# A change to a kernel

A Trainium2 kernel in raw Bass. Each change is traced through the code before it is run; then its result is given, and at the end why.

## The inputs

From the reference program:

~~~python
D_MODEL = 1024
BATCH = 1
SEQ = 256
DEPTH = 2
N_MEM = 256
HEAD_DIM = 64
EPS = 1e-6
MASK_VALUE = -1e9
LB_FLOOR = 1e-30
FOX_W = D_MODEL // 4
FOX_H = FOX_W // HEAD_DIM
FOX_BLOCK = 128
HG_W = D_MODEL // 4
HG_H = HG_W // HEAD_DIM
HG_K = HEAD_DIM
HG_V = HEAD_DIM
HG_CHUNK = 64
M2_W = D_MODEL // 2
M2_P = HEAD_DIM
M2_H = M2_W // M2_P
M2_G = 2
M2_N = 128
M2_CONV = 4
M2_CHUNK = 128
M2_CONV_CH = M2_W + 2 * M2_G * M2_N
D_MIX = FOX_W + HG_W + M2_W
IN_SPLITS = (FOX_W, FOX_W, FOX_W, FOX_H, HG_W, HG_W, HG_W, HG_W, M2_W, M2_CONV_CH, M2_H)
D_IN = 3 * FOX_W + FOX_H + 4 * HG_W + M2_W + M2_CONV_CH + M2_H
XA_H = 4
XA_D = D_MODEL // XA_H
D_FF = 128 * ((8 * D_MODEL // 3 + 127) // 128)
N_EXPERTS = 8
TOP_K = 2
MOE_BLOCK = 128
N_DENSE = (DEPTH + 1) // 2
N_MOE = DEPTH // 2
kernel_name = 'hybrid_fox_hgrn2_ssd_moe_trunk'
~~~

The reference program's inputs, by name, type and shape:

~~~text
x: float32 [1, 256, 1024]
mem: float32 [1, 256, 1024]
mix_norm_w: float32 [2, 1024]
w_in: float32 [2, 1024, 3340]
fox_f_bias: float32 [2, 4]
fox_norm_w: float32 [2, 256]
hg_lb_raw: float32 [2, 256]
hg_norm_w: float32 [2, 256]
m2_conv_w: float32 [2, 4, 1024]
m2_conv_b: float32 [2, 1024]
m2_dt_bias: float32 [2, 8]
m2_a_log: float32 [2, 8]
m2_d: float32 [2, 8]
m2_norm_w: float32 [2, 512]
w_out: float32 [2, 1024, 1024]
xa_norm_w: float32 [2, 1024]
xa_mem_norm_w: float32 [2, 1024]
xa_w_q: float32 [2, 1024, 1024]
xa_w_kv: float32 [2, 1024, 2048]
xa_w_o: float32 [2, 1024, 1024]
ffn_norm_w: float32 [2, 1024]
ffn_w1: float32 [1, 1024, 5632]
ffn_w2: float32 [1, 2816, 1024]
moe_router: float32 [1, 1024, 8]
moe_w1: float32 [1, 8, 1024, 5632]
moe_w2: float32 [1, 8, 2816, 1024]
final_norm_w: float32 [1024]
~~~

## The kernel

This version passes the check below. Parts that the changes do not touch are left out, as marked.

~~~python
from contextlib import ExitStack
import numpy as np
import concourse.bass as bass
from concourse import mybir
ALU = mybir.AluOpType
ACT = mybir.ActivationFunctionType
F32 = mybir.dt.float32
F32R = mybir.dt.float32r
U32 = mybir.dt.uint32
AX = mybir.AxisListType
P = 128
D = 1024
S = 256
NT = S // P
KT = D // P
# ... lines 16 to 18 left out
NE = 8
DH = 64
FOX_H, HG_H, M2_H = 4, 4, 8
EPS = 1e-6
# ... lines 23 to 29 left out
GATES = 256 + FOX_H + M2_H
RING = 4
XRING = 6
HRING = 3
# ... lines 34 to 38 left out
FFN_CHUNKS = W1_CHUNKS + W2_CHUNKS
PROJ = (("gate_small", "R"), ("hq_hf", "T"), ("fq_fk", "T"), ("fv_hi", "R"), ("xbc0", "T"), ("xbc1", "T"),
        ("z", "R"), ("xk0", "T"), ("xk1", "T"), ("xv0", "R"), ("out0", "R"), ("out1", "R"), ("xv1", "R"),
# ... lines 42 to 57 left out
for _name, _w in (("lb_raw", 4), ("router", KT * NE), ("final_w", D)):
    PCOL[_name] = (_n, _n + _w)
    _n += _w
NPAR = _n
# ... lines 62 to 68 stand in the diff
def constants():
# ... lines 70 to 79 stand in the diff
    masks = [r[:, None] == r[None, :]]
    for half in LEVELS:
        same = (r[:, None] // (2 * half)) == (r[None, :] // (2 * half))
        masks.append(same & ((r[:, None] // half) % 2 == 0) & ((r[None, :] // half) % 2 == 1))
    return np.stack(masks, axis=1).astype(np.uint32).reshape(P, -1)
def build(nc, x, mem, par, con, lvl, lin_w, ffn_w, out):
    groups = []
    for layer in range(DEPTH):
# ... lines 88 to 95 left out
    def chunk0(layer, name=None):
        base = layer * (LIN_CHUNKS + FFN_CHUNKS)
        return base + (LIN_CHUNKS if name is None else CIDX[name, 0])
    def last_chunk(layer, name):
        return layer * (LIN_CHUNKS + FFN_CHUNKS) + CIDX[name, 1]
    MOE0 = chunk0(1)
# ... lines 102 to 104 left out
    with ExitStack() as ctx:
        def sb(name, shape, dt=F32):
            return ctx.enter_context(nc.sbuf_tensor(name, shape, dt))[:]
        def sem(name):
            return ctx.enter_context(nc.semaphore(name))
# ... lines 110 to 126 left out
        kX = kvX[:, 0:2 * D].rearrange("p (k s) -> p k s", k=KT)
# ... lines 128 to 137 left out
        def carve(at, *shape):
            n = int(np.prod(shape))
            assert at + n <= ARENA, at + n
            v = arena[:, at:at + n]
            if len(shape) == 1:
                return v
            names = "abcd"[:len(shape)]
            return v.rearrange(f"p ({' '.join(names)}) -> p {' '.join(names)}",
                               **{c: s for c, s in zip(names[1:], shape[1:])})
        def const(name):
            return consts[:, CCOL[name][0]:CCOL[name][1]]
        def par_(name, layer=None):
# ... lines 150 to 171 left out
        Ql = carve(14368, 2, 2 * S)
        Kl = carve(15392, 2, 2 * S)
        ScT = carve(16416, FOX_H * NT, P)
        Mm = carve(8736, M2_H, 3 * P)
# ... lines 176 to 183 stand in the diff
        memrows = carve(8736, NT, D)
        qX = carve(0, KT, S)
        Px = carve(2048, 4 * NT, S)
        PTx = carve(11264, 4, 2, S)
        hTh, hTl = (over(name, at, NF * S).rearrange("p (f s) -> p f s", f=NF)
                    for name, at in (("hTh", 0), ("hTl", NF * S)))
# ... lines 190 to 194 left out
        xhTh, xhTl = (over(name, at, NF * P).rearrange("p (f s) -> p f s", f=NF)
                      for name, at in (("xhTh", 0), ("xhTl", NF * P)))
        xnh, xnl = (over(name, at, NT * D).rearrange("p (t d) -> p t d", t=NT)
                    for name, at in (("xnh", 2 * NF * P), ("xnl", 2 * NF * P + NT * D)))
# ... lines 199 to 208 left out
        X12, AX12, EX12, Z12, ZZ12, PO12, SP12, A12 = (
# ... lines 210 to 235 left out
        pb = ctx.enter_context(nc.psum_tensor("pb", [P, 8, 512], F32))[:]
# ... lines 237 to 255 left out
        ss_ready = sem("ss_ready")
# ... lines 257 to 286 left out
        hg_sel = sem("hg_sel")
        hg_wide = sem("hg_wide")
        hg_o = sem("hg_o")
        hg_ok = sem("hg_ok")
# ... lines 291 to 297 stand in the diff
        m2_y = sem("m2_y")
        q_half = sem("q_half")
        xa_lg = sem("xa_lg")
        xa_max = sem("xa_max")
        xa_p = sem("xa_p")
# ... lines 303 to 345 left out
        def projected(eng, name, layer):
            eng.wait_ge(w_used, last_chunk(layer, name) + 1)
# ... lines 348 to 400 left out
        def _(pool):
            pool.wait_ge(first_in, 32)
            roots = [0]
            def root(cols):
                pool.wait_ge(ss_ready, roots[0] + 1)
                roots[0] += 1
                ss, rs = (v.rearrange("p (t c) -> p t c", c=10)[:, :, cols] for v in (ssq, rstd))
# ... lines 408 to 410 left out
            def root_rows():
                pool.wait_ge(ss_ready, roots[0] + 1)
# ... lines 413 to 415 left out
            def exponents(layer, lv):
# ... lines 417 to 437 left out
                nc.gpsimd.tensor_tensor(e[:, :, 1, 64:P], c[:, :, 1, 64:P],
                                        c[:, :, 1, 63:64].to_broadcast([P, 2, 64]), ALU.add).then_inc(pool_c, 1)
                pool.wait_ge(pool_c, layer + 1)
                nc.gpsimd.tensor_tensor(e[:, :, 0, 0:64], e[:, :, 0, 0:64], end, ALU.add).then_inc(hg_d, 1)
            def root_tile(t):
                pool.wait_ge(ss_ready, roots[0] + 1)
# ... lines 444 to 463 left out
        def _(act):
            split, squares = [0], [0]
            def split_to(n):
                while split[0] <= min(n, MOE0 - 1):
                    m = split[0]
                    act.wait_ge(slot_loaded[m % RING], 16 * (m // RING + 1))
                    if m >= HRING:
                        act.wait_ge(w_used, m - HRING + 1)
                    c = slice(0, width(m))
                    nc.scalar.activation(whi[:, m % HRING, c], raw[:, m % RING, c], ACT.Copy).then_inc(hi_ready, 1)
                    split[0] += 1
            def after(name, layer):
                split_to(last_chunk(layer, name) + HRING)
# ... lines 477 to 489 left out
            def normalise_tile(t, root):
                act.wait_ge(rs_ready, root)
                nc.scalar.activation(xn[:, t, :], h[:, t, :], ACT.Copy, scale=rstd[:, t:t + 1]).then_inc(xn_act, 1)
            def turn_out(no, dst, w, parts=range(4)):
                for b in parts:
                    act.wait_ge(turned, no + b + 1)
                    for i in range(2):
                        k = 2 * b + i
                        ins = nc.scalar.activation(dst[:, k, :], pb[:, turn_bank(no, b), i * S:(i + 1) * S], ACT.Copy,
                                                   scale=w[:, k:k + 1])
                    ins.then_inc(xT_hi, 1)
            def turn_out_tile(layer, what, w, t, parts=range(4)):
                for b in parts:
                    act.wait_ge(turned, turn_no(layer, what) + 4 * t + b + 1)
                    for i in range(2):
                        k = 2 * b + i
                        ins = nc.scalar.activation(xTh[:, k, t * P:(t + 1) * P],
                                                   pb[:, tile_bank(what, t, b), i * P:(i + 1) * P], ACT.Copy,
                                                   scale=w[:, k:k + 1])
                    ins.then_inc(xT_hi, 1)
            def take(name, layer, *ops):
                after(name, layer)
                projected(act, name, layer)
                b = bank(name, layer)
                for dst, a, z, func, scale, one in ops:
                    src = pb[:, b:b + 2, a:z] if one is None else pb[:, b + one, a:z]
                    ins = nc.scalar.activation(dst, src, func, scale=scale)
                ins.then_inc(lin_act, 1)
            def first_chunk(p, c):
                act.wait_ge(x_loaded[c], 16 * (1 + p * NE * FFN_CHUNKS // XRING))
                act.wait_ge(w_used, moe_chunk(p) + c - HRING + 1)
                nc.scalar.activation(whi[:, (MOE0 + c) % HRING, :], xraw_slots[c], ACT.Copy).then_inc(hi_ready, 1)
            def cols(ap):
                return ap.rearrange("p a s -> p (a s)")
            def tiles(ap):
                return ap.rearrange("p (b a) s -> p b (a s)", b=2)
            for layer in range(DEPTH):
                mix_w, gate0 = par_("mix_w", layer), chunk0(layer, PROJ[0][0])
                if layer == 0:
                    act.wait_ge(lbx_ready, 1)
                    nc.scalar.activation(lbe, lbe, ACT.Exp).then_inc(lbx_ready, 1)
# ... lines 531 to 536 left out
                else:
# ... lines 538 to 542 left out
                    act.wait_ge(w_used, chunk0(0) + FFN_CHUNKS)
# ... lines 544 to 549 left out
                if layer == 0:
                    act.wait_ge(tables_in, 32)
                    nc.scalar.activation(router_parts[:, :, 0, :], par_("router").rearrange("p (k e) -> p k e", e=NE),
                                         ACT.Copy).then_inc(router_split, 1)
# ... lines 554 to 557 left out
                for dst, odd, at in ((Qf, 0, 64), (Qf, 1, 0), (Kf, 0, 96), (Kf, 1, 32)):
                    rows = slice(at, at + 32)
                    unit = const("ident")[rows, at:at + 1].unsqueeze(2).to_broadcast([32, FOX_H // 2, S])
                    ins = nc.scalar.activation(dst[rows, odd:FOX_H:2, :], unit, ACT.Copy)
# ... lines 562 to 564 left out
                nc.scalar.activation(aexp, par_("a_log", layer), ACT.Exp)
                nc.scalar.activation(EX12, AX12, ACT.Exp, scale=-1.0).then_inc(e12_ready, 1)
                act.wait_ge(lin_act, evac_count(("hq_hf", layer)))
                nc.scalar.activation(hr, cols(hfT), ACT.Exp, scale=-1.0).then_inc(hg_e, 1)
                after("fq_fk", layer)
                projected(act, "fq_fk", layer)
                for one, dst, scale in ((0, Qf, DH ** -0.5), (1, Kf, 1.0)):
                    src = pb[:, bank("fq_fk", layer) + one, :].rearrange("p (a s) -> p a s", a=FOX_H // 2)
                    for odd in range(2):
                        r = slice(DH * odd, DH * odd + DH)
                        ins = nc.scalar.activation(dst[r, odd:FOX_H:2, :], src[r], ACT.Copy, scale=scale)
                ins.then_inc(lin_act, 1)
                turn_out(turn_no(layer, "mem"), memTh, par_("mem_w", layer))
                split_to(last_chunk(layer, "fv_hi") + 1)
                act.wait_ge(fox_c, layer + 1)
                sums = pb[:, 4, :].rearrange("p (a s) -> p a s", a=FOX_H // 2)
                for dst, odd, at in ((Kf, 1, 0), (Qf, 1, 32), (Kf, 0, 64), (Qf, 0, 96)):
                    rows = slice(at, at + 32)
                    ins = nc.scalar.activation(dst[rows, odd:FOX_H:2, :], sums[rows], ACT.Copy)
                ins.then_inc(fox_rows, 1)
                take("fv_hi", layer, (vtok, 0, 512, ACT.Copy, 1.0, None))
# ... lines 586 to 588 left out
                for hd in range(FOX_H):
                    for t in range(NT):
                        a, z = (0, P) if t == 0 else (P, 3 * P)
                        i = t * FOX_H + hd
# ... lines 593 to 598 stand in the diff
                    for b in range(2):
                        ins = nc.scalar.activation(
                            xraw[:, 4 * i + 2 * b:4 * i + 2 * b + 2, 3:],
                            pb[:, bank(f"xbc{i}", layer) + b, :].rearrange("p (a s) -> p a s", a=2), ACT.Copy)
                    ins.then_inc(lin_act, 1)
                def last_tap(i):
                    cw, cb = par_("conv_w", layer), par_("conv_b", layer)
                    act.wait_ge(lin_act, evac_count((f"xbc{i}", layer)))
                    for c in range(4 * i, 4 * i + 4):
                        ins = nc.scalar.activation(xcv[:, c, :], xraw[:, c, 3:3 + S], ACT.Identity,
                                                   scale=cw[:, 4 * c + 3:4 * c + 4], bias=cb[:, c:c + 1])
# ... lines 610 to 614 left out
                split_to(chunk0(layer, "xbc1") + HRING)
                def select_wide(lv):
# ... lines 617 to 621 left out
                    for k in range(0, P, 2 * half):
                        ins = nc.scalar.activation(ScT[k:k + half, :, k + half:k + 2 * half],
                                                   scores[k:k + half, :, k + half:k + 2 * half], ACT.Copy)
                    ins.then_inc(hg_wide, 1)
                for lv in range(1, NL):
                    act.wait_ge(hg_d, layer * (NL - 1) + lv)
                    act.wait_ge(hg_qk, layer * NL + max(1, lv - 1))
                    nc.scalar.activation(El[:, (lv - 1) % 2, :], Dl[:, (lv - 1) % 2, :], ACT.Exp).then_inc(hg_x, 1)
# ... lines 630 to 633 left out
                    if lv - 2 in WIDE:
                        select_wide(lv - 2)
                select_wide(NL - 2)
                split_to(chunk0(layer, "z") + HRING)
# ... lines 638 to 652 stand in the diff
                turn_out(turn_no(layer, "mixed"), xTh, par_("out_w", layer), range(2, 4))
                after("out0", layer)
                after("out1", layer)
                mean_square(h)
                split_to(chunk0(layer, "xv1") + HRING)
                turn_out(turn_no(layer, "xa"), xTh, par_("xa_w", layer))
                take("xv1", layer, (vX[:, :, 512:1024], 0, 512, ACT.Copy, 1.0, None))
                def queries(i, c):
                    act.wait_ge(w_used, last_chunk(layer, f"xq{i}") + c)
                    k = 4 * i + 2 * c
                    nc.scalar.activation(qX[:, k:k + 2, :].rearrange("p a s -> p (a s)"),
                                         pb[:, bank(f"xq{i}", layer) + c, :], ACT.Copy,
                                         scale=256 ** -0.5).then_inc(lin_act if c else q_half, 1)
                def softmax_exp(hd):
                    act.wait_ge(xa_max, 4 * layer + hd + 1)
                    for t in range(NT):
                        n = 2 * hd + t
                        ins = nc.scalar.activation(Px[:, n, :], pb[:, 4 + hd, t * S:(t + 1) * S], ACT.Exp,
                                                   bias=nmax[:, n:n + 1], accum_out=rsum[:, n:n + 1])
                    ins.then_inc(xa_p, 1)
                def weights_turned(hd):
                    act.wait_ge(xa_pt, 4 * layer + hd + 1)
                    nc.scalar.activation(PTx[:, hd, :, :].rearrange("p m s -> p (m s)"), pb[:, 4 + hd, :],
                                         ACT.Copy).then_inc(xa_pta, 1)
                def outputs_hi(i):
                    act.wait_ge(xa_o, 4 * layer + 2 * i + 2)
                    nc.scalar.activation(xTh[:, 4 * i:4 * i + 4, :].rearrange("p (b a) s -> p b (a s)", a=2),
                                         pb[:, 4 + 2 * i:6 + 2 * i, :], ACT.Copy).then_inc(xa_oh, 1)
                queries(0, 0)
                split_to(last_chunk(layer, "xq1") - 1)
                queries(0, 1)
                split_to(last_chunk(layer, "xq1") + 1)
# ... lines 685 to 697 left out
                if layer == DEPTH - 1:
                    nc.scalar.activation(rank_before, const("before"), ACT.Copy)
                    nc.scalar.activation(rank_ones, const("ones"), ACT.Copy).then_inc(rank_tables, 1)
# ... lines 701 to 707 left out
                if layer == 0:
                    for j in range(NF // 2):
                        split_to(chunk0(0) + 2 * j + 1 + HRING)
                        act.wait_ge(w_used, chunk0(0) + 2 * j + 2)
# ... lines 712 to 714 left out
                        nc.scalar.activation(hTh[:, 2 * j:2 * j + 2, :], gated[:, j % 2, :, :],
                                             ACT.Copy).then_inc(hT_hi, 1)
                    split_to(chunk0(0) + FFN_CHUNKS - 3 + HRING)
            for t in range(NT):
# ... lines 719 to 722 left out
                nc.scalar.activation(xnh[:, t, :], xn[:, t, :], ACT.Copy).then_inc(xn_hi, 1)
            act.wait_ge(rt_cols, 1)
            nc.scalar.activation(lgT[0:2 * NE, :], pb[0:2 * NE, 0, 0:S], ACT.Copy).then_inc(rt_copied, 1)
# ... lines 726 to 728 left out
            nc.scalar.activation(ge, gd, ACT.Exp).then_inc(rt_e, 1)
            def experts(p):
# ... lines 731 to 739 left out
                def outputs_hi(expert):
                    act.wait_ge(w_used, expert * FFN_CHUNKS + MOE0)
                    nc.scalar.activation(yh.rearrange("p (a c) -> p a c", a=2), pb[:, 2:4, :],
                                         ACT.Copy).then_inc(y_hi, 1)
                def selections_turned(pair):
                    act.wait_ge(selT_psum, pair + 1)
                    nc.scalar.activation(selT.rearrange("p e s -> p (e s)"), pb[:, 6, :],
                                         ACT.Copy).then_inc(selT_ready, 1)
                def two_experts(pair, last):
                    for e in range(2):
                        expert = pair * 2 + (e + p * NE)
                        done = [HRING]
                        def split_experts(m):
                            while done[0] <= m and not (last and e * FFN_CHUNKS + done[0] >= 2 * FFN_CHUNKS):
                                c = e * FFN_CHUNKS + done[0]
                                at = pair * (2 * FFN_CHUNKS) + (moe_chunk(p) + c)
                                act.wait_ge(x_loaded[c % XRING], pair * (2 * FFN_CHUNKS // XRING * 16) + 16 * (
                                    c // XRING + 1 + p * NE * FFN_CHUNKS // XRING))
                                act.wait_ge(w_used, at - HRING + 1)
                                nc.scalar.activation(whi[:, (MOE0 + c) % HRING, :], xraw_slots[c % XRING],
                                                     ACT.Copy).then_inc(hi_ready, 1)
# ... lines 761 to 786 left out
                nc.scalar.activation(yh[:, 0:512], pb[:, 2, :], ACT.Copy).then_inc(last_hi, 1)
                act.wait_ge(w_used, (p + 1) * NE * FFN_CHUNKS + MOE0)
                nc.scalar.activation(yh[:, 512:D], pb[:, 3, :], ACT.Copy).then_inc(last_hi, 1)
                return more if p == 0 else None
            def hidden_hi(eng, j, expert):
                eng.wait_ge(hid_turned, expert * (NF // 2) + (j + 1))
                nc.scalar.activation(xhTh[:, 2 * j:2 * j + 2, :],
                                     pb[:, 4 + j % 2, 0:2 * P].rearrange("p (f s) -> p f s", f=2),
                                     ACT.Copy).then_inc(hT_hi, 1)
# ... lines 796 to 802 left out
        def _(pe):
            ident = const("ident")
            upto, after, before, ones = const("upto"), const("after"), const("before"), const("ones")
            ones_after = consts[:, CCOL["ones"][0]:CCOL["ones"][0] + 2 * P]
            upto_ones = consts[:, CCOL["upto"][0]:CCOL["upto"][0] + 2 * P]
# ... lines 808 to 852 left out
            def project(name, layer, act_in, chunks=(0, 1), norm=None):
                g = GI[name, layer]
                prev = groups[g - 2]
                if 0 in chunks and g >= 2 and prev[0] != "w1":
                    pe.wait_ge(lin_dve if by_dve(prev) else lin_act, evac_count(prev))
                b = bank(name, layer)
                for c in chunks:
                    n = layer * (LIN_CHUNKS + FFN_CHUNKS) + CIDX[name, c]
                    pe.wait_ge(lo_ready, n + 1)
                    if PROJ[PIDX[name]][1] == "T":
                        w = [part.rearrange("p (k m) -> p k m", k=KT) for part in parts(n)]
                        for i in range(2):
                            for k in range(KT):
                                if norm and c == 0 and i == 0:
                                    columns_ready(layer, norm, k)
                                mm = split_product(pb[:, b + c, i * S:(i + 1) * S],
                                                   [part[:, k, i * P:(i + 1) * P] for part in w],
                                                   [part[:, k, :] for part in act_in], k == 0, k == KT - 1)
                    else:
                        w = [part.rearrange("p (k m) -> p k m", k=KT // 2) for part in parts(n)]
                        for t in range(NT):
                            for kk in range(KT // 2):
                                k = c * (KT // 2) + kk
                                if norm and t == 0:
                                    columns_ready(layer, norm, k)
                                mm = split_product(pb[:, b + t, 0:width(n) // (KT // 2)],
                                                   [part[:, k, t * P:(t + 1) * P] for part in act_in],
                                                   [part[:, kk, :] for part in w], k == 0, k == KT - 1)
                    mm.then_inc(w_used, 1)
            X, M = (xTh, xTl), (memTh, memTl)
            for layer in range(DEPTH):
# ... lines 884 to 886 left out
                else:
# ... lines 888 to 893 left out
                    rows_product("gate_small", layer, X, 0, 1, norm="mix")
                    rows_product("gate_small", layer, X, 1, 1, norm="mix")
                project("hq_hf", layer, X)
                project("fq_fk", layer, X)
                pe.wait_ge(tables_in, 32)
                turn(turn_no(layer, "mem"), rows_no(layer, "mem"))
                project("fv_hi", layer, X, (0,))
                pe.wait_ge(fox_w, layer + 1)
                pe.wait_ge(xT_lo, turn_no(layer, "mem") + 1)
                for a in range(FOX_H // 2):
                    o = pb[:, 4, a * S:(a + 1) * S]
                    nc.tensor.matmul(o[:, 0:P], Wf[:, 0, a, :], upto, start=True, stop=True)
                    nc.tensor.matmul(o[:, P:S], Wf[:, 0, a, :], ones, start=True, stop=False)
                    mm = nc.tensor.matmul(o[:, P:S], Wf[:, 1, a, :], upto, start=False, stop=True)
                mm.then_inc(fox_c, 1)
                project("fv_hi", layer, X, (1,))
# ... lines 910 to 913 left out
                for hd in range(FOX_H):
                    b = pb[:, 4 + hd, 0:3 * P]
                    nc.tensor.matmul(b[:, 0:P], Qf[:, hd, 0:P], Kf[:, hd, 0:P], start=True, stop=False)
                    nc.tensor.matmul(b[:, 0:P], ident, const("neg"), start=False, stop=True)
                    nc.tensor.matmul(b[:, P:3 * P], Qf[:, hd, P:S], Kf[:, hd, :], start=True, stop=False)
                    mm = nc.tensor.matmul(b[:, 2 * P:3 * P], ident, const("neg"), start=False, stop=True)
                mm.then_inc(fox_lg, 1)
                project("xbc0", layer, X, (0,))
                pe.wait_ge(fox_p, layer + 1)
                for hd in range(FOX_H):
                    for i in range(3):
                        n = 3 * hd + i
# ... lines 926 to 934 stand in the diff
                    o = pb[:, 7, :].rearrange("p (t h d) -> p t h d", t=NT, h=FOX_H)
                    nc.tensor.matmul(o[:, 0, hd, :], PTf[:, hd, 0, :], v[:, 0, :], start=True, stop=True)
                    nc.tensor.matmul(o[:, 1, hd, :], PTf[:, hd, 1, :], v[:, 0, :], start=True, stop=False)
                    mm = nc.tensor.matmul(o[:, 1, hd, :], PTf[:, hd, 2, :], v[:, 1, :], start=False, stop=True)
                mm.then_inc(fox_o, 1)
                project("xbc1", layer, X, (1,))
                pe.wait_ge(fox_ok, layer + 1)
                for lv in range(NL):
# ... lines 943 to 951 left out
                    for hd in range(HG_H):
                        r = slice(DH * (hd % 2), DH * (hd % 2) + DH)
# ... lines 954 to 965 left out
                    if lv in (1, 3):
                        project("z", layer, X, ((lv - 1) // 2,))
                project("xk0", layer, M, (0,))
                pe.wait_ge(hg_sel, (layer + 1) * (MASKED + 1))
                pe.wait_ge(hg_wide, (layer + 1) * len(WIDE))
                for hd in range(HG_H):
                    v = vtok[:, :, 256 + hd * DH:256 + (hd + 1) * DH]
                    at = 4 * (hd % 2) + 2 * (hd // 2)
                    o = pb[:, 7, :].rearrange("p (t h d) -> p t h d", t=NT, h=HG_H)
                    nc.tensor.matmul(o[:, 0, hd, :], ScT[:, at, :], v[:, 0, :], start=True, stop=True)
                    nc.tensor.matmul(o[:, 1, hd, :], ScO[:, at // 2, :], v[:, 0, :], start=True, stop=False)
# ... lines 977 to 984 stand in the diff
                    nc.tensor.matmul(pb[:, 4 + g, S:S + P], B[:, P:S], C[:, P:S], start=True, stop=True)
                for t in range(NT):
# ... lines 987 to 1007 stand in the diff
                    o = slice(hd * DH, (hd + 1) * DH)
                    nc.tensor.matmul(pb[:, 4, o], Mm[:, hd, 0:P], xh[:, 0, :], start=True, stop=True)
                    nc.tensor.matmul(pb[:, 5, o], Mm[:, hd, P:2 * P], xh[:, 0, :], start=True, stop=False)
# ... lines 1011 to 1017 stand in the diff
                project("out0", layer, X, (1,), norm="mixed")
                project("out1", layer, X, (1,))
                project("xv1", layer, M)
                turn(turn_no(layer, "xa"), rows_no(layer, "xa"))
                project("xq0", layer, X, norm="xa")
                project("xq1", layer, X, (0,))
                def attend(hd):
# ... lines 1025 to 1028 left out
                    for t in range(NT):
                        for k in range(2):
                            mm = nc.tensor.matmul(pb[:, 4 + hd, t * S:(t + 1) * S],
                                                  qX[:, 2 * hd + k, t * P:(t + 1) * P], kX[:, 2 * hd + k, :],
# ... lines 1033 to 1067 left out
                rows_product("xo1", layer, X, 1, 0).then_inc(tile0_done, 1)
# ... lines 1069 to 1264 left out
        def _(dve):
            chain, split = [0], [0]
            V = nc.vector
            def link(ins):
                chain[0] += 1
                ins.then_inc(dve_c, 1)
                dve.wait_ge(dve_c, chain[0])
            def split_to(n):
                while split[0] <= min(n, MOE0 - 1):
                    m = split[0]
                    dve.wait_ge(hi_ready, m + 1)
                    c = slice(0, width(m))
                    V.tensor_tensor(wlo[:, m % RING, c], raw[:, m % RING, c], whi[:, m % HRING, c].bitcast(F32),
                                    ALU.subtract).then_inc(lo_ready, 1)
                    split[0] += 1
            def after(name, layer):
                split_to(last_chunk(layer, name) + HRING)
# ... lines 1282 to 1285 left out
            def rstd_of(src):
# ... lines 1287 to 1290 left out
                V.tensor_scalar(ssq[:, 0:NT], ssq[:, 0:NT], EPS, None, ALU.add).then_inc(ss_ready, 1)
# ... lines 1292 to 1326 left out
            def bc(ap, n):
                return ap.unsqueeze(2).to_broadcast([P, ap.shape[1], n])
# ... lines 1329 to 1332 left out
            def add_rows(name, layer, half):
                projected(dve, name, layer)
                b = bank(name, layer)
                for t in (1, 0):
                    hh = h[:, t, half * 512:(half + 1) * 512]
                    V.tensor_tensor(hh, hh, pb[:, b + t, :], ALU.add).then_inc(lin_dve if t == 0 else (
# ... lines 1339 to 1351 left out
            for layer in range(DEPTH):
# ... lines 1353 to 1370 left out
                else:
# ... lines 1372 to 1374 left out
                    V.tensor_scalar(ssq[:, 1:2], ssq[:, 1:2], EPS, None, ALU.add).then_inc(ss_ready, 1)
# ... lines 1376 to 1426 left out
                link(V.scalar_tensor_tensor(out=PO12, in0=PO12, scalar=1.0, in1=Z12, op0=ALU.add, op1=ALU.mult))
                link(V.tensor_scalar(X12, X12, 0.0, None, ALU.max))
                link(V.scalar_tensor_tensor(out=SP12, in0=PO12, scalar=2.0, in1=X12, op0=ALU.mult, op1=ALU.add))
                for t in range(NT):
                    V.tensor_scalar(A12[:, t, 0:4], SP12[:, t, 0:4], -1.0, None, ALU.mult)
                    ins = V.scalar_tensor_tensor(out=A12[:, t, 4:12], in0=SP12[:, t, 4:12], scalar=-1.0, in1=aexp,
# ... lines 1433 to 1435 left out
                for odd in range(2):
                    V.tensor_copy(Wf[:, :, :, 64 - 64 * odd], SP12[:, :, odd:FOX_H:2])
                    ins = V.tensor_copy(Wf[:, :, :, 96 - 64 * odd], A12[:, :, odd:FOX_H:2])
                ins.then_inc(fox_w, 1)
                after("fq_fk", layer)
# ... lines 1441 to 1443 left out
                link(V.tensor_scalar(hr, he, 1.0, None, ALU.add))
                link(V.reciprocal(hr, hr))
                for a in range(2):
                    i = 2 * layer + a
                    c = slice(a * S, (a + 1) * S)
                    V.scalar_tensor_tensor(out=hk[:, c], in0=he[:, c], scalar=lb1m[:, i:i + 1], in1=hr[:, c],
                                           op0=ALU.mult, op1=ALU.mult)
                    ins = V.tensor_scalar(hl[:, c], hr[:, c], lb1m[:, i:i + 1], lbfl[:, i:i + 1], ALU.mult, ALU.add)
# ... lines 1452 to 1455 left out
                hq = hqT.rearrange("p a s -> p (a s)")
                V.tensor_scalar(hq, hq, DH ** -0.5, None, ALU.mult)
                V.memset(ScT, 0.0).then_inc(hg_qk, 1)
                split_to(last_chunk(layer, "fv_hi") + 2)
# ... lines 1460 to 1465 stand in the diff
                                            op0=ALU.mult, op1=ALU.add))
                V.tensor_tensor_scan(hc, const("restart"), hl, 0.0, ALU.mult, ALU.add).then_inc(hg_scan, 1)
                dve.wait_ge(fox_pt, layer + 1)
                V.tensor_copy(PTf.rearrange("p h i q -> p (h i q)"),
# ... lines 1470 to 1472 left out
                split_to(chunk0(layer, "xbc1") + HRING)
                dve.wait_ge(fox_o, layer + 1)
                V.tensor_tensor(xn[:, :, 0:256].rearrange("p t (h d) -> p t h d", d=DH),
                                pb[:, 7, :].rearrange("p (t h d) -> p t h d", t=NT, h=FOX_H),
                                rinv.rearrange("p (t h) -> p t h", t=NT).unsqueeze(3).to_broadcast([P, NT, FOX_H, DH]),
# ... lines 1478 to 1488 left out
                def select(lv):
# ... lines 1490 to 1497 left out
                    else:
                        if n:
                            dve.wait_ge(hg_sel, n)
                        V.copy_predicated(ScT, lmask[:, lv, :].unsqueeze(1).to_broadcast([P, 8, P]),
                                          pb[:, b:b + 2, :].rearrange("p b (i q) -> p (b i) q", q=P)
                                          ).then_inc(hg_sel, 1)
                for lv in range(1, NL):
                    operands(lv)
                    if lv == 3:
                        convolve(1)
                    if lv - 1 < MASKED:
# ... lines 1509 to 1529 stand in the diff
                    V.tensor_tensor(xcd[:, t, :].rearrange("p (h d) -> p h d", d=DH), tokens, bc(SP12[:, t, 4:12], DH),
# ... lines 1531 to 1553 stand in the diff
                link(V.tensor_tensor(om, om, zs, ALU.mult))
                link(V.tensor_tensor(sqh, om, om, ALU.mult))
                link(V.tensor_reduce(ss[:, :, 8:10], sqh.rearrange("p t (h d) -> p t h d", d=256), AX.X, ALU.add))
                V.tensor_scalar(ss[:, :, 8:10], ss[:, :, 8:10], 1.0 / 256, EPS, ALU.mult, ALU.add).then_inc(ss_ready, 1)
                turn_out(turn_no(layer, "mixed"), xTh, xTl, par_("out_w", layer), range(2))
                root()
                for t in range(NT):
                    a = xn[:, t, 512:1024].rearrange("p (h d) -> p h d", d=256)
                    ins = V.tensor_tensor(a, a, bc(rs[:, t, 8:10], 256), ALU.mult)
                ins.then_inc(xn_ready, 1)
                after("xk1", layer)
                after("xv0", layer)
                turn_out(turn_no(layer, "mixed"), xTh, xTl, par_("out_w", layer), range(2, 4))
                split_to(chunk0(layer, "out0") + HRING)
                add_rows("out0", layer, 0)
                after("out0", layer)
# ... lines 1570 to 1572 left out
                after("out1", layer)
                split_to(chunk0(layer, "xv1") + HRING)
                turn_out(turn_no(layer, "xa"), xTh, xTl, par_("xa_w", layer))
                after("xv1", layer)
                def softmax_max(hd):
                    dve.wait_ge(xa_lg, 4 * layer + hd + 1)
                    V.tensor_reduce(nmax[:, 2 * hd:2 * hd + 2],
                                    pb[:, 4 + hd, :].rearrange("p (t m) -> p t m", t=NT), AX.X,
                                    ALU.max, negate=True).then_inc(xa_max, 1)
                def softmax_scale(hd):
                    c = slice(2 * hd, 2 * hd + 2)
                    dve.wait_ge(xa_p, 4 * layer + hd + 1)
                    link(V.reciprocal(rinv[:, c], rsum[:, c]))
                    V.tensor_tensor(Px[:, c, :], Px[:, c, :], bc(rinv[:, c], S), ALU.mult).then_inc(xa_pn, 1)
# ... lines 1587 to 1628 left out
                V.tensor_scalar(ssq[:, 0:1], ssq[:, 0:1], EPS, None, ALU.add).then_inc(ss_ready, 1)
# ... lines 1630 to 1634 left out
                V.scalar_tensor_tensor(out=ssq[:, 1:2], in0=ssq[:, 2:3], scalar=EPS, in1=ssq[:, 3:4], op0=ALU.add,
                                       op1=ALU.add).then_inc(ss_ready, 1)
# ... lines 1637 to 1643 left out
                if layer == 0:
# ... lines 1645 to 1661 left out
                    V.tensor_scalar(ssq[:, 0:1], ssq[:, 0:1], EPS, None, ALU.add).then_inc(ss_ready, 1)
                    normalise_tile(0)
                    dve.wait_ge(w_used, chunk0(0) + FFN_CHUNKS)
# ... lines 1665 to 1681 left out
            V.tensor_tensor(routed_r, oh, lg, ALU.add).then_inc(rt_sum, 1)
# ... lines 1683 to 1692 left out
                        ins = V.tensor_scalar(sel[:, t, e, :], const("iota"), pos[:, p, t, bass.ds(pair * 2 + e, 1)],
                                              None, ALU.is_equal)
# ... lines 1695 to 1724 left out
            def experts(p):
# ... lines 1726 to 1789 left out
                for half in range(2):
# ... lines 1791 to 1794 left out
                    for t in range(NT):
                        dve.wait_ge(last_spread, 4 * p + 2 * half + t + 1)
                        V.scalar_tensor_tensor(out=h[:, t, c], in0=pb[:, 4 + 2 * half + t, :],
                                               scalar=gates[:, t, NE:NE + 1], in1=h[:, t, c],
                                               op0=ALU.mult, op1=ALU.add).then_inc(last_added, 1)
# ... lines 1800 to 1812 left out
def kernel(**inputs):
# ... lines 1814 to 1821 left out
    for l in range(DEPTH):
        heads = np.concatenate([a["fox_norm_w"][l], a["hg_norm_w"][l], a["m2_norm_w"][l]])
# ... lines 1824 to 1873 left out
~~~

## The check

Each version is built for the chip and then run in the instruction-level simulator with its race detector on. The run must end, and the outputs must be finite and agree with the reference within bounds. A version can fail by a data race, a semaphore race, a deadlock, NaN or inf, wrong values, a read of memory that it has not written, or a refusal by the build. The simulator fills memory that was never written with NaN and refuses most reads of bytes that still belong to an earlier tile. The race detector takes semaphore waits and drains, with what follows from them, as order. Queue order serves between TensorE's matmuls and transposes, except in the row-tile case below; on another engine it does not order a compute instruction's write after an earlier compute instruction's read, whatever the distance. It also counts as data races, when nothing orders them, two engines on one PSUM bank and 32-partition quadrant, reads included; two matmuls from different row tiles of one tiling mode into one bank and quadrant; and two Pool instructions in which different Q7 cores both read or both write the same 16 partitions, the cores being counted from each operand's start partition. A wait on an engine's compute instruction covers its earlier compute instructions. Most reads of SBUF or PSUM bytes last written under another tensor's name are refused, padding included.

## Change 1, to the kernel above

~~~diff
--- before.py
+++ after.py
@@ -62,7 +62,7 @@
 CCOL = {}
 _n = 0
 for _name, _w in (("ident", P), ("minus_half", 20), ("neg", P), ("upto", P), ("ones", P), ("after", P), ("m2mask", 3 * P),
-                  ("before", P), ("restart", 2 * S), ("iota", P), ("pair", NE)):
+                  ("before", P), ("restart", 2 * S), ("iota", P), ("pair", NE), ("units", 3)):
     CCOL[_name] = (_n, _n + _w)
     _n += _w
 NCONST = _n
@@ -70,10 +70,12 @@
     r = np.arange(P)
     upto = (r[:, None] <= r[None, :]).astype(np.float32)
     one = np.ones((P, P), np.float32)
+    even, odd = (np.arange(P)[:, None] % 32 == 0) * 1.0, (np.arange(P)[:, None] % 32 == 1) * 1.0
     restart = np.broadcast_to((np.arange(2 * S) % 64 != 0).astype(np.float32), (P, 2 * S))
     parts = [np.eye(P, dtype=np.float32), np.full((P, 20), -0.5), (upto - np.eye(P)) * NEG, upto, one, (r[:, None] > r[None, :]) * 1.0,
              upto, one, upto, upto - np.eye(P), restart, np.broadcast_to(np.arange(P), (P, P)),
-             (r[:, None] % NE == np.arange(NE)[None, :]) & (r[:, None] < 2 * NE)]
+             (r[:, None] % NE == np.arange(NE)[None, :]) & (r[:, None] < 2 * NE),
+             np.concatenate([even, odd, -odd], axis=1)]
     return np.concatenate([p.astype(np.float32) for p in parts], axis=1)
 def level_masks():
     r = np.arange(P)
@@ -176,8 +178,9 @@
         CBs = carve(11808, 2, 3 * P)
         xs = carve(12576, NT, 512)
         xcd = carve(4608, NT, 512)
-        ALm = carve(14368, NT, M2_H, P)
-        ABm = carve(2560, M2_H, P)
+        Wm = carve(9760, NT, 2, P)
+        Km = carve(2560, 2, S)
+        Qm = carve(3072, 2, S)
         ytmp = carve(3584, NT, 512)
         sq = carve(4608, NT, D)
         sqh = carve(5632, NT, 512)
@@ -291,7 +294,9 @@
         m2_t = sem("m2_t")
         m2_xs = sem("m2_xs")
         m2_cb = sem("m2_cb")
-        m2_a = sem("m2_a")
+        m2_w = sem("m2_w")
+        m2_c = sem("m2_c")
+        m2_rows = sem("m2_rows")
         m2_seg = sem("m2_seg")
         m2_e = sem("m2_e")
         m2_m = sem("m2_m")
@@ -593,6 +598,11 @@
                         ins = nc.scalar.activation(Pf[:, hd, a:z], pb[:, 4 + hd, a:z], ACT.Exp,
                                                    bias=nmax[:, i:i + 1], accum_out=rsum[:, i:i + 1])
                 ins.then_inc(fox_p, 1)
+                act.wait_ge(m2_c, layer + 1)
+                even, odd, less = (const("units")[:, i:i + 1] for i in range(3))
+                sums = pb[:, 7, :].rearrange("p (r s) -> p r s", r=2)
+                nc.scalar.activation(Qm, sums, ACT.Identity, scale=even, bias=odd)
+                nc.scalar.activation(Km, sums, ACT.Identity, scale=less, bias=even).then_inc(m2_rows, 1)
                 def take_xbc(i):
                     after(f"xbc{i}", layer)
                     projected(act, f"xbc{i}", layer)
@@ -638,15 +648,15 @@
                 act.wait_ge(conv_ready, layer + 1)
                 nc.scalar.activation(xcv, xcv, ACT.Silu).then_inc(xcv_ready, 1)
                 take("z", layer, (zs, 0, 512, ACT.Silu, 1.0, None))
-                split_to(last_chunk(layer, "xk0") + 2)
+                def decays(r):
+                    act.wait_ge(m2_seg, 2 * layer + r + 1)
+                    nc.scalar.activation(Mm[:, 4 * r:4 * r + 4, :], pb[:, 4:8, 0:3 * P], ACT.Exp).then_inc(m2_e, 1)
+                decays(0)
+                take("xk0", layer, (tiles(kX[:, 0:4, :]), 0, 512, ACT.Copy, 1.0, None))
                 act.wait_ge(m2_t, layer + 1)
                 nc.scalar.activation(xs, pb[:, 6:8, :], ACT.Copy).then_inc(m2_xs, 1)
-                take("xk0", layer, (tiles(kX[:, 0:4, :]), 0, 512, ACT.Copy, 1.0, None))
-                for r in range(2):
-                    act.wait_ge(m2_seg, 2 * layer + r + 1)
-                    nc.scalar.activation(Mm[:, 4 * r:4 * r + 4, :], pb[:, 4:8, 0:3 * P], ACT.Exp).then_inc(m2_e, 1)
-                    if r == 1:
-                        split_to(chunk0(layer, "xk1") + HRING)
+                split_to(chunk0(layer, "xk1") + HRING)
+                decays(1)
                 take("xk1", layer, (tiles(kX[:, 4:8, :]), 0, 512, ACT.Copy, 1.0, None))
                 turn_out(turn_no(layer, "mixed"), xTh, par_("out_w", layer), range(2))
                 take("xv0", layer, (vX[:, :, 0:512], 0, 512, ACT.Copy, 1.0, None))
@@ -926,9 +936,16 @@
                         mm = nc.tensor.transpose(pb[:, 4 + n // 4, (n % 4) * P:(n % 4 + 1) * P],
                                                  Pf[:, hd, i * P:(i + 1) * P], ident)
                 mm.then_inc(fox_pt, 1)
+                pe.wait_ge(m2_w, layer + 1)
+                for rnd in range(2):
+                    o = pb[:, 7, rnd * S:(rnd + 1) * S]
+                    nc.tensor.matmul(o[:, 0:P], Wm[:, 0, rnd, :], const("after"), start=True, stop=True)
+                    mm = nc.tensor.matmul(o[:, P:S], Wm[:, 1, rnd, :], upto, start=True, stop=True)
+                mm.then_inc(m2_c, 1)
                 pe.wait_ge(lin_act, evac_count(("fv_hi", layer)))
                 project("xbc0", layer, X, (1,))
                 project("xbc1", layer, X, (0,))
+                pe.wait_ge(m2_rows, layer + 1)
                 pe.wait_ge(fox_ptc, layer + 1)
                 for hd in range(FOX_H):
                     v = vtok[:, :, hd * DH:(hd + 1) * DH]
@@ -977,8 +994,20 @@
                     mm = nc.tensor.matmul(o[:, 1, hd, :], ScT[:, at + 1, :], v[:, 1, :], start=False, stop=True)
                 mm.then_inc(hg_o, 1)
                 project("xk0", layer, M, (1,))
+                def segments(rnd):
+                    for i in range(4):
+                        r = slice(32 * i, 32 * i + 32)
+                        nc.tensor.matmul(pb[:, 4 + i, 0:2 * P], Km[r, rnd, 0:P], Qm[r, rnd, :], start=True, stop=True)
+                    for i in range(4):
+                        r = slice(32 * i, 32 * i + 32)
+                        mm = nc.tensor.matmul(pb[:, 4 + i, 2 * P:3 * P], Km[r, rnd, P:S], Qm[r, rnd, P:S], start=True,
+                                              stop=True)
+                    mm.then_inc(m2_seg, 1)
+                pe.wait_ge(hg_ok, layer + 1)
+                segments(0)
+                project("xk1", layer, M, (0,))
                 pe.wait_ge(xcv_ready, layer + 1)
-                pe.wait_ge(hg_ok, layer + 1)
+                pe.wait_ge(m2_e, 2 * layer + 1)
                 for g in range(2):
                     B, C = xcv[:, 4 + g, :], xcv[:, 6 + g, :]
                     nc.tensor.matmul(pb[:, 4 + g, 0:S], B[:, 0:P], C, start=True, stop=True)
@@ -987,21 +1016,11 @@
                     for c in range(4):
                         mm = nc.tensor.transpose(pb[:, 6 + t, c * P:(c + 1) * P], xcv[:, c, t * P:(t + 1) * P], ident)
                 mm.then_inc(m2_t, 1)
-                pe.wait_ge(m2_a, layer + 1)
+                project("xk1", layer, M, (1,))
                 pe.wait_ge(m2_cb, layer + 1)
                 pe.wait_ge(m2_xs, layer + 1)
-                for rnd in range(2):
-                    if rnd:
-                        project("xk1", layer, M, (0,))
-                        pe.wait_ge(m2_e, 2 * layer + 1)
-                    for i in range(4):
-                        hd = 4 * rnd + i
-                        b = pb[:, 4 + i, :]
-                        nc.tensor.matmul(b[:, 0:2 * P], ALm[:, 0, hd, :], upto_ones, start=True, stop=False)
-                        nc.tensor.matmul(b[:, P:2 * P], ABm[:, hd, :], upto, start=False, stop=True)
-                        mm = nc.tensor.matmul(b[:, 2 * P:3 * P], ALm[:, 1, hd, :], upto, start=True, stop=True)
-                    mm.then_inc(m2_seg, 1)
-                project("xk1", layer, M, (1,))
+                segments(1)
+                project("xv0", layer, M, (0,))
                 pe.wait_ge(m2_m, 2 * layer + 2)
                 for hd in range(M2_H):
                     xh = xcd[:, :, hd * DH:(hd + 1) * DH]
@@ -1011,7 +1030,7 @@
                     mm = nc.tensor.matmul(pb[:, 5, o], Mm[:, hd, 2 * P:3 * P], xh[:, 1, :], start=False, stop=True)
                 mm.then_inc(m2_y, 1)
                 turn(turn_no(layer, "mixed"), rows_no(layer, "heads"), range(2))
-                project("xv0", layer, M)
+                project("xv0", layer, M, (1,))
                 project("out0", layer, X, (0,), norm="mixed")
                 turn(turn_no(layer, "mixed"), rows_no(layer, "m2"), range(2, 4))
                 project("out1", layer, X, (0,))
@@ -1460,6 +1479,11 @@
                 dve.wait_ge(fox_lg, layer + 1)
                 V.tensor_reduce(nmax[:, 0:4], pb[:, 4:8, 0:P], AX.X, ALU.max, negate=True)
                 V.tensor_reduce(nmax[:, 4:8], pb[:, 4:8, P:3 * P], AX.X, ALU.max, negate=True).then_inc(fox_max, 1)
+                for t in range(NT):
+                    at = Wm[:, t, :, :].rearrange("p r (i x) -> p r i x", x=32)[:, :, :, 0:2]
+                    log = A12[:, t, 4:12].rearrange("p (r i) -> p r i", r=2).unsqueeze(3).to_broadcast([P, 2, 4, 2])
+                    ins = V.tensor_scalar(at, log, 2.0 * t - 1.0, None, ALU.mult)
+                ins.then_inc(m2_w, 1)
                 after("fv_hi", layer)
                 dve.wait_ge(hg_l, layer + 1)
                 link(V.scalar_tensor_tensor(out=hl, in0=hc, scalar=-60.0 * float(np.log(2.0)) / 2.0 ** 60, in1=hl,
@@ -1509,21 +1533,20 @@
                         select(lv - 1)
                 select(NL - 1)
                 split_to(chunk0(layer, "z") + HRING)
-                V.tensor_copy(ABm, bc(A12[:, 1, 4:12], P))
-                for t in range(NT):
-                    ins = V.tensor_tensor(ALm[:, t, :, :], const("after").unsqueeze(1).to_broadcast([P, M2_H, P]),
-                                          bc(A12[:, t, 4:12], P), ALU.mult)
-                ins.then_inc(m2_a, 1)
                 dve.wait_ge(hg_o, layer + 1)
                 V.tensor_copy(xn[:, :, 256:512], pb[:, 7, :].rearrange("p (t c) -> p t c", t=NT)).then_inc(hg_ok, 1)
                 ss = ssq.rearrange("p (t c) -> p t c", c=10)
                 rs = rstd.rearrange("p (t c) -> p t c", c=10)
                 heads = xn[:, :, 0:512]
                 after("z", layer)
+                dve.wait_ge(hg_ok, layer + 1)
+                link(V.tensor_tensor(sqh, heads, heads, ALU.mult))
+                link(V.tensor_reduce(ss[:, :, 0:8], sqh.rearrange("p t (h d) -> p t h d", d=DH), AX.X, ALU.add))
+                V.tensor_scalar(ss[:, :, 0:8], ss[:, :, 0:8], 1.0 / DH, EPS, ALU.mult, ALU.add).then_inc(ss_ready, 1)
+                after("xk0", layer)
                 dve.wait_ge(m2_t, layer + 1)
                 V.tensor_tensor(CBs, pb[:, 4:6, 0:3 * P], const("m2mask").unsqueeze(1).to_broadcast([P, 2, 3 * P]),
                                 ALU.mult).then_inc(m2_cb, 1)
-                after("xk0", layer)
                 dve.wait_ge(m2_xs, layer + 1)
                 for t in range(NT):
                     tokens = xs[:, t, :].rearrange("p (h d) -> p h d", d=DH)
@@ -1531,23 +1554,22 @@
                                     ALU.mult)
                     V.tensor_tensor(ytmp[:, t, :].rearrange("p (h d) -> p h d", d=DH), tokens,
                                     bc(par_("m2_d", layer), DH), ALU.mult)
-                dve.wait_ge(hg_ok, layer + 1)
-                link(V.tensor_tensor(sqh, heads, heads, ALU.mult))
-                link(V.tensor_reduce(ss[:, :, 0:8], sqh.rearrange("p t (h d) -> p t h d", d=DH), AX.X, ALU.add))
-                V.tensor_scalar(ss[:, :, 0:8], ss[:, :, 0:8], 1.0 / DH, EPS, ALU.mult, ALU.add).then_inc(ss_ready, 1)
-                dve.wait_ge(m2_cb, layer + 1)
-                for rnd in range(2):
+                def decayed(rnd):
                     dve.wait_ge(m2_e, 2 * layer + rnd + 1)
                     m = Mm[:, 4 * rnd:4 * rnd + 4, :]
-                    V.tensor_tensor(m, m, CBs[:, rnd, :].unsqueeze(1).to_broadcast([P, 4, 3 * P]),
-                                    ALU.mult).then_inc(m2_m, 1)
-                split_to(chunk0(layer, "xk1") + HRING)
+                    V.scalar_tensor_tensor(out=m, in0=m, scalar=1.0,
+                                           in1=CBs[:, rnd, :].unsqueeze(1).to_broadcast([P, 4, 3 * P]),
+                                           op0=ALU.min, op1=ALU.mult).then_inc(m2_m, 1)
+                dve.wait_ge(m2_cb, layer + 1)
+                decayed(0)
                 root()
                 for t in range(NT):
                     a = xn[:, t, 0:512].rearrange("p (h d) -> p h d", d=DH)
                     ins = V.tensor_tensor(a, a, bc(rs[:, t, 0:8], DH), ALU.mult)
                 link(ins)
                 V.tensor_tensor(xn[:, :, 256:512], xn[:, :, 256:512], gate, ALU.mult).then_inc(xn_ready, 1)
+                split_to(chunk0(layer, "xk1") + HRING)
+                decayed(1)
                 dve.wait_ge(m2_y, layer + 1)
                 om = xn[:, :, 512:1024]
                 link(V.tensor_tensor(om, ytmp, pb[:, 4:6, :], ALU.add))
~~~

### Trace

1. Hunks in order.
 - CCOL gains `("units", 3)`; `constants()` appends `[even, odd, -odd]`.
 - ALm and ABm go. Wm is at 9760..10272, Km at 2560..3072, Qm at 3072..3584.
 - Semaphore m2_a goes; m2_w, m2_c and m2_rows arrive.
 - ACT: after fox_p, Qm and Km come from bank 7. `decays(0)` moves ahead of xk0 and xs.
 - PE: the m2_c matmuls use bank 7; `segments` uses 32-row tiles into banks 4..7; the two halves of xk1 move and xv0 is split.
 - DVE: Wm is written after fox_max; the head squares move ahead of m2_t; `decayed` clamps with min and interleaves with `root()`.

2. Constants. The name list ends "pair", "units" and the parts list ends with the pair matrix and a [128,3] block, so widths and order agree. All columns ride in `consts`, and ACT already has `act.wait_ge(tables_in, 32)` in layer 0. SBUF growth is 12 bytes a partition, less than matters.

3. Wm is only partly written: `[:, :, :, 0:2]` of every 32 columns. Are the other 30 never written, and so NaN? `memrows = carve(8736, NT, D)` covers 8736..10784 in the same arena, and Wm lies exactly on memrows[:, 1, 0:512]. The PE's `turn(turn_no(layer, "mem"), rows_no(layer, "mem"))` precedes fox_lg, so written finite data lies there unless an unprinted tile replaced it, which would also be written data. The spare columns then produce finite rubbish in spare output partitions of bank 7.

4. Does the rubbish survive? Qm = sums·even + odd and Km = sums·(−odd) + even. Partition 32i: Qm = c, Km = 1. Partition 32i+1: Qm = 1, Km = −c. Partitions 32i+2..31: scale 0 and bias 0, giving 0 for finite sums. The 32-row product is therefore c_q − c_k, and the rubbish vanishes.

5. The arithmetic of c. With t=0 the factor is −1 and with t=1 it is +1. For q < 128, c = −Σ_{j>q} A0[j], through "after" (k > q). For q ≥ 128, c = Σ_{j≤q} A1[j], through upto. Within tile 0, c_q − c_k = Σ_{k<j≤q} A0; across tiles it is Σ_{j>k} A0 + Σ_{j≤q} A1; within tile 1 likewise. Heads: `(r i)` puts head 4r+i at column group i of round r, matching `Mm[:, 4 * r:4 * r + 4]` and bank 4+i. The column layout 0:2P and 2P:3P matches the old one.

6. Where k > q, the difference is now positive rather than 0, so Exp can grow large, perhaps to inf. `op0=ALU.min` with scalar 1.0 brings that back to 1, and CBs is 0 there through m2mask. An allowed entry exceeds 1 only by rounding. So no 0·inf is formed. Whether the intermediate really overflows depends on unprinted inputs; the outputs stay finite.

7. Wm ordering. DVE writes after `dve.wait_ge(fox_lg, layer + 1)`; the PE's mem turn is earlier on that queue, and a wait covers earlier PE instructions. A12 has long been written and feeds Wf beforehand. PE reads Wm after m2_w. ACT later overwrites 9760..10272 through `decays(0)`, after it has waited m2_c. Operand shapes are [P,2,4,2] on both sides, which is legal for VectorE.

8. Bank 7 early. The fox transposes use n = 0..11, so banks 4, 5 and 6. Bank 7 last held head 3's logits, read by DVE (before fox_max) and ACT (before fox_p); PE has waited fox_p, and also m2_w, which follows the DVE reads. ACT reads bank 7 after m2_c; PE's fox_o writes there only after `pe.wait_ge(m2_rows, layer + 1)`. No pair is left open.

9. Does that handshake deadlock? m2_w is issued before `after("fv_hi")`. PE between fox_p and m2_rows needs xbc0 chunk 1 and xbc1 chunk 0; ACT's earlier `take("fv_hi")` splits through last+3, which is xbc1 chunk 0, and DVE's `after("fv_hi")` splits equally far. ACT then needs only m2_c. It drains.

10. Row tiles. Round 0 issues tiles 0, 32, 64 and 96 into banks 4, 5, 6 and 7, then the same tile-bank pairs again. Different row tiles never share a bank. The Trainium skill's tensor engine page allows operands starting at 0/32/64/96 and states that matmuls complete in program order, so the one increment on i = 3 covers all eight. The second `start=True` clears only the bits of a bank, not data already complete.

11. Banks around `segments(0)`: bank 7's hg output was copied before hg_ok, and the select reads of the score banks precede it on DVE and ACT (through hg_sel and hg_wide). Next, CB into 4 and 5 and transposes into 6 and 7 wait `m2_e, 2 * layer + 1`, after ACT has read all four. `segments(1)` waits m2_cb (4, 5) and m2_xs (6, 7). The y matmuls wait m2_m = 2·layer+2, which follows both m2_e values. Closed for both layers: layer 1 uses 3 and 4.

12. Weight pipeline. xk1 chunk 0 = z last+3: ACT's `take("z")` and DVE's `after("z")` reach it, needing only z used. xk1 chunk 1 and xv0 chunk 0 come from `after("xk0")` on both; ACT gets there after decays(0), which needs only segments(0). xv0's group −2 is xk0, evacuated by ACT before it waits m2_t. ACT's split to xk1+3 is xv0 chunk 1, needing xk1 chunk 0 used, done before m2_t. No cycle.

13. xv0 split into (0,) and (1,): an "R" group accumulates k 0..3 then 4..7, as z and fv_hi already do split. Between them sit the y matmuls in 4 and 5 and the turn of heads. The turn banks are not printed, so nothing more can be claimed.

14. DVE moves. The squares wait hg_ok themselves before reading heads. `decayed(0)` waits m2_e and DVE waits m2_cb on its own CBs. Pool's order of ss_ready uses is unchanged. m2_m(2) comes after xn_ready; `root()` needs only Pool.

15. Earlier lifetimes: Km/Qm at 2560, Mm[0:4], and sqh at 5632 (now before m2_t). A tile live there would be hit. ytmp starts at 3584, xcd is 4608..5632 and CBs at 11808, all clear. The carves of the fox, conv and hg tiles are left out, so no clash can be shown.

16. Weighing up: no certain fault appears. The riskiest new accesses are the unwritten Wm columns, closed by memrows under them and the zero scale, and the large exponentials, closed by `op0=ALU.min`. The forecast is a pass, with residual doubt over hidden carves.

Verdict before the run: it passes the check (chance of passing: 75 in 100).

### Result

The version produced NaN or inf.

~~~text
NonfiniteError: dt.float32@pb_set+2048:[[4096, 128], [512, 4], [1, 384]]_acted has 1296 nonfinite elements, 0.6591796875%
~~~

## Trying a fix

The message names the result of the ScalarE read of `pb[:, 4:8, 0:3 * P]`: 128 partitions, four banks from column 2048, 384 columns. That is the Exp in `decays`; 1296 of its 196608 results are nonfinite. The old masked products gave 0 where k > q. The new `segments` gives c_q − c_k, which there is minus a sum of negative logs, hence positive, and past about 88 Exp overflows. Step 6 saw the growth but relied on `op0=ALU.min`, which VectorE applies only after Exp has written inf. The repair must bound the exponent at 0 beforehand. Relu with scale −1, then Exp with scale −1, does so within `decays` for both rounds, leaving the row-tiled matmuls alone. The in-place pair needs a semaphore, since ScalarE queue order does not cover it.

~~~diff
--- before.py
+++ after.py
@@ -298,4 +298,5 @@
         m2_c = sem("m2_c")
         m2_rows = sem("m2_rows")
+        m2_clip = sem("m2_clip")
         m2_seg = sem("m2_seg")
         m2_e = sem("m2_e")
@@ -651,5 +652,8 @@
                 def decays(r):
                     act.wait_ge(m2_seg, 2 * layer + r + 1)
-                    nc.scalar.activation(Mm[:, 4 * r:4 * r + 4, :], pb[:, 4:8, 0:3 * P], ACT.Exp).then_inc(m2_e, 1)
+                    m = Mm[:, 4 * r:4 * r + 4, :]
+                    nc.scalar.activation(m, pb[:, 4:8, 0:3 * P], ACT.Relu, scale=-1.0).then_inc(m2_clip, 1)
+                    act.wait_ge(m2_clip, 2 * layer + r + 1)
+                    nc.scalar.activation(m, m, ACT.Exp, scale=-1.0).then_inc(m2_e, 1)
                 decays(0)
                 take("xk0", layer, (tiles(kX[:, 0:4, :]), 0, 512, ACT.Copy, 1.0, None))
~~~

Exp now receives only values at or below 0, so it cannot overflow; allowed entries keep their value apart from positive rounding, and masked entries become 1 before CBs zeroes them. The clip counts run 1, 2 and 3, 4 over the two layers, and `m2_e` still follows the PSUM read. One semaphore is added. The remaining risk is a hidden clash of the earlier Mm, Km or Qm writes with left-out carves. Chance of passing: 77 in 100.

The patched version passed the check.

The run confirms that bounding the exponent before Exp ends the nonfinite results, and no second fault shows; the patched version was not run on a chip. For the check this is a cure: Exp's argument cannot be positive. It gives up the single activation from PSUM, adding a pass through `Mm`, a semaphore and a wait. `op0=ALU.min` in `decayed` now has at most rounding to catch and could go.

## Why change 1 failed

The deciding rule is the check's own: inf in an activation's result fails, even where a later instruction removes it. Before the change, the product of `after` and `upto` gave 0 wherever k ≥ q in the two diagonal blocks, so Exp saw no positive argument there. By the code, `min` turns an inf into 1, and the zero that `m2mask` leaves in `CBs` then gives 0.

On a chip. Only the checker objects to this; by the code and the pages no harm to the result on a chip follows (not run).

The trace in hindsight. Step 6 went wrong. It saw that the difference "is now positive rather than 0, so Exp can grow large, perhaps to inf", then closed on `op0=ALU.min` and "the outputs stay finite". It assumed that only final outputs are tested. The check lists "NaN or inf" as a failure in its own right, and the message shows it raised on an activation's result.

The step also left the size to unprinted inputs, though the printed code shows the scale of the risk: up to 127 decays are summed, so a mean of about 0.7 overflows. The clamp itself shows that values above 1 were expected.

Step 16 repeats the error by naming that clamp as the closing line. The closure of the rubbish columns in steps 3 and 4 fits the result: the patched version leaves `Wm`, `Qm` and `Km` as they are.

To carry over. When a masked sum inside an exponential is replaced by a difference of running sums, look at the masked-out entries as well. Where the difference there can grow past what Exp can hold, it has to be bounded; if the check rejects inf in intermediate results, the bound must come before the Exp.
